# A change to a kernel

A Trainium2 kernel in raw Bass. Each change is traced through the code before it is run; then its result is given, and at the end why.

## The inputs

From the reference program:

~~~python
D_MODEL = 1024
BATCH = 1
SEQ = 1024
DEPTH = 1
A_HEADS = 4
A_QK_DIM = 64
A_WIDTH = A_HEADS * 2 * A_QK_DIM
Q_BLOCK = 128
N_BUCKETS = 32
MAX_DISTANCE = 128
B_HEADS = 4
B_HEAD_DIM = 64
B_WIDTH = B_HEADS * B_HEAD_DIM
B_DECAY_LORA = 64
B_AAA_LORA = 64
B_GATE_LORA = 128
B_LNX_EPS = 64e-5
C_GROUPS = 4
C_GROUP_DIM = 64
C_WIDTH = C_GROUPS * C_GROUP_DIM
CHUNK = 128
A_COLS = 3 * A_WIDTH
B_COLS = 3 * B_WIDTH + B_DECAY_LORA + B_AAA_LORA + B_GATE_LORA
C_COLS = 2 * C_WIDTH
IN_COLS = A_COLS + B_COLS + C_COLS
MIX_WIDTH = A_WIDTH + B_WIDTH + C_WIDTH
N_EXPERTS = 64
TOP_K = 8
N_GROUPS = 8
TOPK_GROUPS = 4
EXPERTS_PER_GROUP = N_EXPERTS // N_GROUPS
D_EXPERT = 256
D_SHARED = 256
ROUTED_SCALE = 2.5
EXPERT_BLOCK = 256
RMS_EPS = 1e-6
kernel_name = 'hybrid_diffattn_rwkv7_gmlp_moe_block'
~~~

The reference program's inputs, by name, type and shape:

~~~text
x: float32 [1, 1024, 1024]
c: float32 [1, 1024]
w_ada: float32 [1, 1024, 6144]
b_ada: float32 [1, 6144]
norm_pre_mix: float32 [1, 1024]
norm_post_mix: float32 [1, 1024]
norm_pre_ffn: float32 [1, 1024]
norm_post_ffn: float32 [1, 1024]
w_in: float32 [1, 1024, 3072]
w_out: float32 [1, 1024, 1024]
rel_bias_table: float32 [32, 4]
diff_lambda: float32 [1, 4, 64]
diff_subln: float32 [1, 128]
rwkv_mu: float32 [1, 1024]
rwkv_w0: float32 [1, 256]
rwkv_w2: float32 [1, 64, 256]
rwkv_a0: float32 [1, 256]
rwkv_a2: float32 [1, 64, 256]
rwkv_g2: float32 [1, 128, 256]
rwkv_k_k: float32 [1, 256]
rwkv_k_a: float32 [1, 256]
rwkv_r_k: float32 [1, 4, 64]
rwkv_lnx_g: float32 [1, 256]
rwkv_lnx_b: float32 [1, 256]
gmlp_ln_g: float32 [1, 256]
gmlp_ln_b: float32 [1, 256]
gmlp_w_s: float32 [1, 4, 128, 128]
gmlp_b_s: float32 [1, 4, 128]
router_w: float32 [1, 1024, 64]
router_bias: float32 [1, 64]
exp_w1: float32 [1, 64, 1024, 256]
exp_w3: float32 [1, 64, 1024, 256]
exp_w2: float32 [1, 64, 256, 1024]
shared_w1: float32 [1, 1024, 256]
shared_w3: float32 [1, 1024, 256]
shared_w2: float32 [1, 256, 1024]
~~~

## The kernel

This version passes the check below. Parts that the changes do not touch are left out, as marked.

~~~python
import concourse.bass as bass
from concourse import mybir
from contextlib import ExitStack
import math
import numpy as np
F32 = mybir.dt.float32
F32R = mybir.dt.float32r
ALU = mybir.AluOpType
ACT = mybir.ActivationFunctionType
AX = mybir.AxisListType
P = 128
D = 1024
S = 1024
NT = S // P
# ... lines 15 to 31 left out
class Steps:
    def __init__(self, eng, sem):
        self.eng, self.sem, self.n = eng, sem, 0
# ... lines 35 to 38 left out
    def restart(self):
        self.eng.sem_inc(self.sem, 1)
        self.eng.sem_clear(self.sem)
        self.n = 0
def project(nc, io, dr, keep):
# ... lines 44 to 50 left out
    with ExitStack() as ctx:
        sb = lambda n, s, dt=F32: ctx.enter_context(nc.sbuf_tensor(n, s, dt))
        spent = keep["spent"]
        def sem(n):
            spent.append(ctx.enter_context(nc.semaphore(n)))
            return spent[-1]
        hT = [sb(f"hT_{n}", [P, KC, S], F32R) for n in ("high", "low")]
        hT_at = (nc.sbuf_base + 31) // 32 * 32 - 2 * KC * S * 4
        w_at = hT_at + 2 * KC * S * 4
# ... lines 60 to 72 left out
        bank = [ctx.enter_context(nc.psum_tensor(f"pbank{n}", [P, BANK], F32)) for n in range(8)]
# ... lines 74 to 100 left out
        x_rstd, xn_ready, x_mm, hT_high, hT_low = sem("x_rstd"), [sem(f"xn_ready{b}") for b in range(2)], sem("x_mm"), sem("hT_high_done"), sem("hT_low_done")
# ... lines 102 to 114 left out
        block = ctx.enter_context(nc.Block())
        @block.sync
        def _(sp):
# ... lines 118 to 146 left out
            sp.wait_ge(x_mm, 2 * KC)
# ... lines 148 to 166 left out
            for h in range(AH):
                src = bass.AP(by_dist.tensor, h * P * 3 * P + P - 1, [[3 * P - 1, P], [1, 2 * P]])
# ... lines 169 to 175 left out
        def _(pool):
# ... lines 177 to 189 left out
            pool.wait_ge(x_mm, KC)
# ... lines 191 to 200 left out
        def _(act):
# ... lines 202 to 205 left out
            def split(g, i):
                act.wait_ge(w_in[g % 2][i], g // 2 * 16 + 16)
                act.copy(w_high[g % 2][:, pieces[i], :], w_raw[g % 2][:, pieces[i], :]).then_inc(high_done, 1)
# ... lines 209 to 215 left out
            for i in range(4):
                split(0, i)
# ... lines 218 to 223 left out
            for b in range(2):
                for k in range(KC):
                    if b == 0:
                        act.wait_ge(mod_ready, 1 + k // 4)
                    act.wait_ge(x_mm, b * KC + k + 1)
# ... lines 229 to 239 left out
            def evacuate(u):
# ... lines 241 to 245 left out
                if g == Z:
                    act.copy(z[:, n, :], src[:]).then_inc(proj_read, 1)
                elif g == V:
# ... lines 249 to 254 left out
                    act.copy(keep["v"][:, n, :], src[:]).then_inc(proj_read, 1)
                else:
# ... lines 257 to 263 left out
                    else:
                        act.copy(dst, src[:]).then_inc(proj_read, 1)
            for u in range(6 * UNITS):
                g, n = u // UNITS, u % UNITS
                if n % 2 == 1 and g < 5:
                    if g >= 1 and n == 1:
                        act.wait_ge(proj_mm, g * UNITS)
                    split(g + 1, n // 2)
# ... lines 272 to 282 left out
        def _(dve):
            step = Steps(dve, dve_step)
            tt, ts, stt = dve.tensor_tensor, dve.tensor_scalar, dve.scalar_tensor_tensor
# ... lines 286 to 294 left out
            step.then(ts(e_col[:], e_col[:], 1.0, None, ALU.add))
            step.then(dve.reciprocal(e_col[:], e_col[:]))
            step.then(tt(cond[:], c, e_col[:], ALU.mult))
            def ada_add(part, k, src):
                a = acc[part % 2][:]
                if k == 0:
                    q = ts(a, src, cond[:, 0:1], None, ALU.mult)
# ... lines 302 to 305 left out
            def ada_first_add(n, cs, k):
                a, src = acc[0][:, cs], ada_first[k][:, cs]
                dve.wait_ge(ada_in[n][k], 16)
                if k == 0:
                    q = ts(a, src, cond[:, 0:1], None, ALU.mult)
# ... lines 311 to 331 left out
            for b in range(2):
                for k in range(KC):
                    if b == 0 and k == KC - 1:
                        dve.wait_ge(x_rstd, 2)
                        for t in range(4, NT):
                            ts(x[t], x[t], xs[:, 2, t:t + 1], None, ALU.mult).then_inc(xn_ready[1], 1)
# ... lines 338 to 342 left out
                    else:
                        step.then(ts(zt[:], h_bank(b, k)[:], scale[:, k:k + 1], shift[:, k:k + 1], ALU.mult, ALU.add))
# ... lines 345 to 349 left out
            def gelu_arg(t):
                dve.wait_ge(proj_read, t + 1)
                step.then(tt(zt[:], z[:, t, :], z[:, t, :], ALU.mult))
                step.then(ts(zt[:], zt[:], GELU_3, GELU_1, ALU.mult, ALU.add))
                step.then(tt(zt[:], zt[:], z[:, t, :], ALU.mult))
                ts(zt[:], zt[:], -80.0, None, ALU.max).then_inc(arg_ready, 1)
            def gelu(t):
                v = z[:, t, CW:2 * CW]
                dve.wait_ge(e_ready, t + 1)
                step.then(ts(zt[:], zt[:], 1.0, None, ALU.add))
# ... lines 360 to 362 left out
                step.then(ts(st[:, 1:2], st[:, 0:1], -1.0 / CW, None, ALU.mult))
                ts(v, v, st[:, 1:2], None, ALU.add).then_inc(var_in, 1)
# ... lines 365 to 417 left out
            def bias_of(h):
                dve.wait_ge(bias_mm, h + 1)
                step.then(dve.tensor_copy(st[:, 0:1], ps_s[:, 0:1]))
                ts(bias_rows[:, h, :], ps_s[:, 0:3 * P], st[:, 0:1], None, ALU.subtract).then_inc(bias_rows_ready, 1)
# ... lines 422 to 434 left out
        def _(pe):
# ... lines 436 to 449 left out
            def transpose_x(b, k):
# ... lines 451 to 455 left out
                q.then_inc(x_mm, 1)
# ... lines 457 to 535 left out
def attend(nc, io, dr, keep):
    with ExitStack() as ctx:
        sb = lambda n, s: ctx.enter_context(nc.sbuf_tensor(n, s, F32))
        cleared, keep["spent"] = keep["spent"], []
        spent = keep["spent"]
        def sem(n):
            spent.append(ctx.enter_context(nc.semaphore(n)))
            return spent[-1]
# ... lines 544 to 546 left out
        p = [[sb(f"p{b}{m}", [P, (S, S // 2)[b]]) for m in range(2)] for b in range(2)]
        attn = [sb(f"attn{b}", [P, (S, S // 2)[b]]) for b in range(2)]
# ... lines 549 to 552 left out
        ps_long = ctx.enter_context(nc.psum_tensor("ps_long", [P, 2, S], F32))
        ps_short = ctx.enter_context(nc.psum_tensor("ps_short", [P, 2, S // 2], F32))
        ps_s = (ps_long, ps_short)
        ps_t, ps_o = (ctx.enter_context(nc.psum_tensor(n, [P, BANK], F32)) for n in ("ps_attnT", "ps_o"))
# ... lines 557 to 567 left out
        block = ctx.enter_context(nc.Block())
# ... lines 569 to 586 left out
        def _(act):
# ... lines 588 to 598 left out
            def copy_half(i, x):
# ... lines 600 to 603 left out
                act.copy(aT[i % 2][:, a:z, :], ps_t[:, 0:(z - a) * P].rearrange("p (a n) -> p a n", n=P)).then_inc(t_read, 1)
# ... lines 605 to 624 left out
        def _(dve):
            step = Steps(dve, dve_step)
            tt, ts, stt = dve.tensor_tensor, dve.tensor_scalar, dve.scalar_tensor_tensor
# ... lines 628 to 639 left out
            def lambdas():
# ... lines 641 to 645 left out
                step.then(ts(gain[:], gain[:], 1.0 - LAMBDA_INIT, None, ALU.mult))
                dve.wait_ge(lam_exp, 1)
                step.then(tt(lam[:, 0:1], lam[:, 3:4], lam[:, 2:3], ALU.subtract))
                step.then(ts(lam[:, 0:1], lam[:, 0:1], -LAMBDA_INIT, None, ALU.add))
# ... lines 650 to 712 left out
class Chunk:
    def __init__(self, sb, j):
# ... lines 715 to 725 left out
        self.ys, self.yq, self.yo = f("y", BW), f("y_sq", BW), f("y_out", BW)
# ... lines 727 to 737 left out
def rwkv(nc, io, dr, keep):
    HALF = math.exp(-0.5)
    with ExitStack() as ctx:
        sb = lambda n, s: ctx.enter_context(nc.sbuf_tensor(n, s, F32))
        cleared, keep["spent"] = keep["spent"], []
        spent = keep["spent"]
        def sem(n):
            spent.append(ctx.enter_context(nc.semaphore(n)))
            return spent[-1]
        bank = [ctx.enter_context(nc.psum_tensor(f"bank{n}", [P, BANK], F32)) for n in range(8)]
# ... lines 748 to 763 left out
        y_out = [sem(f"y_out{j}") for j in range(2)]
# ... lines 765 to 772 left out
        ta_mm, taT_ready, U_mm, U_ready, state_mm, state_ready, Y_mm, y_copy, y_var, y_rstd, y_ready = (sem(n) for n in (
            "ta_mm", "taT_ready", "U_mm", "U_ready", "state_mm", "state_ready", "Y_mm", "y_copy", "y_var", "y_rstd", "y_ready"))
# ... lines 775 to 791 left out
        at_mm = lambda c, k, e: (c * 7 + k) * 2 + e + 1
# ... lines 793 to 797 left out
        block = ctx.enter_context(nc.Block())
        @block.sync
        def _(sp):
            sp.wait_ge(keep["rwkv_in"], 16 * 14)
            sp.sem_inc(ready, 1)
            def store(c):
                sp.wait_ge(y_ready, c + 1)
                sp.dma_start(dr["ymix"][c * P:(c + 1) * P, AW:AW + BW], chunk[c % 2].yo[:]).then_inc(y_out[c % 2], 16)
# ... lines 806 to 808 left out
            for t in range(2):
                sp.wait_ge(y_out[t], 16)
# ... lines 811 to 814 left out
            for j in range(2):
                sp.wait_ge(y_out[j], 16 * NT // 2)
        @block.gpsimd
        def _(pool):
# ... lines 819 to 832 left out
            def bonus_value(c):
                w = chunk[c % 2]
                pool.wait_ge(bonus, c + 1)
                if c >= 2:
                    pool.wait_ge(y_ready, c - 1)
# ... lines 838 to 849 left out
        def _(act):
# ... lines 851 to 856 left out
            def copy_pow(c, k, e):
                dst = (pow2, pow4, pow8, None, pow2, pow4)[k]
                act.wait_ge(inv_mm, at_mm(c, k, e))
                if k in (2, 5):
                    q = act.copy(dst[:, e, 0], copies(e)[:, 0:2 * SUB].rearrange("p (h n) -> p h n", h=2))
                else:
                    q = act.copy(dst[:, e], copies(e)[:, 0:4 * SUB].rearrange("p (a h n) -> p a h n", a=2, h=2))
                if k == 4:
                    q = act.copy(rhs_half(chunk[c % 2], e), rhs_sums(e))
                q.then_inc(inv_copy, 1)
            def copy_taT(c):
                act.wait_ge(ta_mm, c + 1)
                act.copy(chunk[c % 2].taT[:], pair(bank[7][:, 2 * P:4 * P])).then_inc(taT_ready, 1)
# ... lines 870 to 882 left out
            def copy_ops(c):
                w = chunk[c % 2]
                act.wait_ge(ops_mm, c + 1)
                act.copy(arT_of[c % 3][:], bank[4][:].rearrange("p (a b n) -> p a b n", a=2, b=2))
                act.copy(w.bkT[:], bank[5][:].rearrange("p (a b n) -> p a b n", a=2, b=2)).then_inc(opsT_ready, 1)
            def copy_y(c):
                act.wait_ge(Y_mm, c + 1)
                if c >= 2:
                    act.wait_ge(y_ready, c - 1)
                act.copy(chunk[c % 2].ys[:], bank[7][:, 0:BW]).then_inc(y_copy, 1)
# ... lines 893 to 900 left out
            def new_state(c, u):
# ... lines 902 to 906 left out
                for e in range(2):
                    q = act.copy(new[half(e), :, e, :], Sx[(i + 1) % 2][half(e)])
# ... lines 909 to 914 left out
            def lr_sigmoid(c):
                act.wait_ge(lr_args, c + 1)
                act.copy(chunk[c % 2].lr[:, 0:64], mixed[c][:, 3 * BW + 64:3 * BW + 128])
                sigmoid(chunk[c % 2].lr[:, 64:256], lr_sig)
            def copy_lrT(c):
                act.wait_ge(lr_mm, c + 1)
                act.copy(chunk[c % 2].lrT[:], bank[6][:, 0:2 * P]).then_inc(lrT_ready, 1)
            def copy_gate(c):
                act.wait_ge(lora_mm, c + 1)
                if c >= 6:
                    act.wait_ge(y_ready, c - 5)
                act.copy(gate[c % 6][:], bank[7][:, 0:BW]).then_inc(g_ready, 1)
            def copy_X(c):
# ... lines 928 to 930 left out
                act.copy(chunk[c % 2].rhs[:, 1, :], bank[7][:, BW:2 * BW]).then_inc(X_ready, 1)
# ... lines 932 to 989 left out
        def _(dve):
            step = Steps(dve, dve_step)
            tt, ts, stt = dve.tensor_tensor, dve.tensor_scalar, dve.scalar_tensor_tensor
# ... lines 993 to 998 left out
            dve.sem_inc(state_ready, 1)
            dve.wait_ge(ready, 1)
            def add(c, k, e):
                w = chunk[c % 2]
                dst, src = (w.inv[:, heads(e), :], sums(e)) if k < 4 else (rhs_half(w, e), rhs_sums(e))
                dve.wait_ge(inv_mm, at_mm(c, k, e))
                tt(dst, dst, src, ALU.add).then_inc(inv_add, 1)
            def lr_arguments(c):
# ... lines 1007 to 1009 left out
                ts(w.lr[:, 64:128], p[:, 3 * BW:3 * BW + 64], 2.0, -80.0, ALU.mult, ALU.max)
                ts(w.lr[:, 128:256], p[:, 3 * BW + 128:], -80.0, None, ALU.max).then_inc(lr_args, 1)
# ... lines 1012 to 1015 left out
            def wa_argument(c):
# ... lines 1017 to 1019 left out
                ts(w.wa[:], w.wa[:], -80.0, None, ALU.max).then_inc(wa_ready, 1)
# ... lines 1021 to 1025 left out
            def kk_sum(c):
# ... lines 1027 to 1029 left out
                ts(s[:, 0, :], s[:, 0, :], 1e-24, None, ALU.max).then_inc(kk_ss, 1)
# ... lines 1031 to 1100 left out
            def y_final(c):
# ... lines 1102 to 1106 left out
                if c >= 2:
                    dve.wait_ge(y_out[c % 2], c // 2 * 16)
                tt(w.yo[:], w.ys[:], w.vb[:], ALU.add).then_inc(y_ready, 1)
# ... lines 1110 to 1365 left out
                    state(c - 1, 1)
                    Y(c - 1)
                if here(c + 2):
                    transpose_lr(c + 2)
                if here(c + 1):
                    grams(c + 1)
                if here(c + 2):
                    lora(c + 2)
                if here(c):
                    inverse(c, 5, 1)
                    inverse(c, 6, 0)
                if here(c + 1):
                    A(c + 1)
                    X(c + 1)
                if here(c):
                    inverse(c, 6, 1)
E, F, TOP_K, NG, TOPK_GROUPS = 64, 256, 8, 8, 4
EG = E // NG
# ... lines 1384 to 1390 stand in the diff
W_OUT_AT, RWKV_AT, BIAS_AT = 191 * 1024, 171 * 1024, 202 * 1024
SLOTS_AT = 20640
XG_AT = [118944, 118944 + 4352, 165536, 165536 + 4352]
LISTS = S // P
DROP = -3.0e38
class RouteLane:
    def __init__(self, sb, bank, j):
        f = lambda n, *s: sb(f"{n}{j}", [P, *s])
        self.t0, self.t1, self.p0, self.p1 = bank[4 * j:4 * j + 4]
        self.ym, self.x, self.x2, self.h2, self.ysh = (f(n, D) for n in ("ymix_tile", "x_in", "x2_tile", "h2_tile", "y_shared"))
        self.yT = None if j == 0 else f("ymixT", KC, P)
        self.h2T = f("h2T", KC, P)
        self.sq = f("squares", D) if j == 0 else None
        self.h2T_high = None if j == 0 else sb("h2T_high1", [P, KC, P], F32R)
        self.st = f("norm_stats", 8)
        self.sc, self.bi, self.cand, self.left, self.sel, self.rw = (f(n, E) for n in (
            "scores", "biased", "candidates", "left", "selected", "route_w"))
# ... lines 1408 to 1410 left out
        self.dest = sb(f"list_dest{j}", [P, TOP_K], mybir.dt.int32)
        self.sg, self.acts, self.aT = f("sh_sig", F), f("sh_act", F), f("sh_actT", FC, P)
def norm_route_experts(nc, io, dr, keep, out):
    with ExitStack() as ctx:
        ends = {}
        def sb(n, s, dt=F32):
            made = ctx.enter_context(nc.sbuf_tensor(n, s, dt))
            ends[n] = nc.sbuf_base
            return made
        sem = lambda n: ctx.enter_context(nc.semaphore(n))
        cleared = keep["spent"]
        banks = ctx.enter_context(nc.psum_tensor("rbank", [P, 8, BANK], F32))
        bank = [banks[:, n, :] for n in range(8)]
        ident, upper, w_out, seen, tab, lists = (keep[n] for n in ("ident", "upper", "w_out", "seen", "tab", "list_ids"))
# ... lines 1425 to 1431 left out
        ones, strict, before = sb("ones", [P, P]), sb("strict", [P, P]), sb("group_before", [P, NG, NG])
# ... lines 1433 to 1447 left out
        thr, iota_b, slot_step, iota_c, empty = sb("thresholds", [E, 8]), sb("iota_b", [P, NB]), sb("slot_step", [E, P]), sb("iota_c", [P, 1]), sb("empty_row", [P, 1])
        cnt, more, nblk, end, ind, nbc = sb("counts", [E, 1]), sb("more", [E, 8]), sb("n_blocks", [E, 1]), sb("end", [E, 1]), sb("ended", [E, NB]), sb("nbc", [E, P])
        row_f, row, list_rows = sb("list_row_f", [P, 1]), sb("list_row", [P, 1], mybir.dt.int32), sb("list_rows", [P, P])
        ps_a, ps_b, ps_c = lane[0].t0, lane[0].t1, lane[1].t0
# ... lines 1452 to 1455 left out
        ym_in, acc_out, idx, idx_ready = keep["ym_in"], keep["acc_out"], keep["idx"], keep["idx_ready"]
        yT_high, yT_low, wo_high, wo_low, ws_high, ws_low, h2T_cast, h2T_low = (sem(n) for n in (
            "r_yT_high", "r_yT_low", "r_wo_high", "r_wo_low", "r_ws_high", "r_ws_low", "r_h2T_high", "r_h2T_low"))
        half_mm, yT_mm, proj_mm, up_mm, hT_mm, pos_mm, route_mm, aT_mm, down_mm = (sem(n) for n in (
# ... lines 1460 to 1464 left out
        sched_mm, sched_sums, sched_ends, row_ready, rows_in, rows_T, tab_done = (sem(n) for n in (
            "s_mm", "s_sums", "s_ends", "s_row_ready", "s_rows_in", "s_rows_T", "s_tab"))
        wt_done, first_in = sem("r_weights"), sem("s_first_in")
        first = sb("first_list", [P, 1])
        w13_in, xg_in = keep["w13_in"], keep["xg_in"]
        keep["x2_out"], keep["tab_done"], keep["rbank"] = x2_out, tab_done, banks
        stage = experts(nc, io, dr, keep, out, ctx)
# ... lines 1472 to 1478 left out
        PIECES = [(which, slice(half * KC // 2, (half + 1) * KC // 2)) for which in range(2) for half in range(2)]
        block = ctx.enter_context(nc.Block())
        @block.sync
        def _(sp):
# ... lines 1483 to 1500 left out
            sp.dma_start(dr["h2"][S:S + P, 0:D], lane[0].ysh[:]).then_inc(zero_out, 16)
            sp.dma_start(dr["h2"][S:S + P, D:], lane[0].ysh[:, 0:E]).then_inc(zero_out, 16)
            sp.dma_start(dr["acc"][S:S + P, :], lane[0].ysh[:]).then_inc(zero_out, 16)
            sp.dma_start(dr["lists"], io["c_lists"]).then_inc(lists_in, 16)
            for r in range(-1, NT + 2):
# ... lines 1506 to 1509 left out
                if r == NT:
                    for j in range(2):
                        sp.wait_ge(lists_out[j], nth(NT) * TOP_K)
                    sp.dma_start(first[:], dr["lists"][0:1, :].rearrange("r p -> p r")).then_inc(first_in, 16)
# ... lines 1514 to 1538 left out
        def _(pool):
# ... lines 1540 to 1544 left out
            for t in range(NT):
                w = lane[t % 2]
                pool.wait_ge(pos_done, t + 1)
                for n in range(TOP_K):
                    pool.indirect_dma_start(flat, bass.IndirectOffsetOnAxis(ap=w.dest[:, n:n + 1], axis=0), ids[:, t:t + 1], None).then_inc(lists_out[t % 2], 16)
# ... lines 1550 to 1554 left out
            pool.indirect_dma_start(list_rows[:], None, dr["lists"], bass.IndirectOffsetOnAxis(ap=row[:], axis=0)).then_inc(rows_in, 16)
# ... lines 1556 to 1561 left out
            for n in range(4):
                pool.wait_ge(idx_ready, n + 1)
                pool.indirect_dma_start(keep["xg"][n][:], None, dr["h2"], bass.IndirectOffsetOnAxis(ap=idx[n][:, 1:2], axis=0),
                                         bounds_check=S - 1, oob_is_err=False).then_inc(xg_in[n], 16)
            stage["gpsimd"](pool)
        @block.scalar
        def _(act):
# ... lines 1569 to 1571 left out
            def y_cast(t):
                w, high = lane[t % 2], y_parts(t)[0]
                act.wait_ge(yT_mm, t + 1)
                act.copy(high[:, 0:4, :], k4(w.t0[:]))
                act.copy(high[:, 4:8, :], k4(w.t1[:])).then_inc(yT_high, 1)
# ... lines 1577 to 1593 left out
            def h_copy(t):
                w = lane[t % 2]
                act.wait_ge(hT_mm, t + 1)
                if t >= 2:
                    act.wait_ge(up_mm, t - 1)
                act.copy(w.h2T[:, 0:4, :], k4(w.t0[:]))
                act.copy(w.h2T[:, 4:8, :], k4(w.t1[:])).then_inc(h2T_done, 1)
            def h_cast(t):
                act.wait_ge(h2T_done, t + 1)
                act.copy(h2T_s[t % 2][0][:], lane[t % 2].h2T[:]).then_inc(h2T_cast, 1)
# ... lines 1604 to 1613 left out
            def shared_out(t):
# ... lines 1615 to 1619 left out
                for n, src in enumerate((w.p0, w.p1)):
                    act.wait_ge(down_mm, 2 * t + n + 1)
                    act.copy(w.ysh[:, n * BANK:(n + 1) * BANK], src[:]).then_inc(ysh_done, 1)
            def split_first():
                act.wait_ge(w13_in[0], 64)
                for which, k in PIECES:
                    act.copy(stage["w13_s"][0][0][:, which, k], stage["w13"][:, 0, which, k]).then_inc(stage["w_high"], 1)
            y_cast(0)
            for k in range(KC):
                act.copy(w_out_s[0][:, k, :], w_out[:, k, :]).then_inc(wo_high, 1)
            y_cast(1)
            for r in range(-1, NT - 2):
# ... lines 1632 to 1645 left out
                if r == 0:
                    act.wait_ge(weights_in, 16 * 4)
                    for which, k in PIECES:
                        act.copy(ws13_s[0][:, which, k], ws13[:, which, k]).then_inc(ws_high, 1)
# ... lines 1650 to 1672 left out
        def _(dve):
            step = Steps(dve, dve_step)
            tt, ts, stt = dve.tensor_tensor, dve.tensor_scalar, dve.scalar_tensor_tensor
# ... lines 1676 to 1713 left out
            def shared_arg(t):
                w = lane[t % 2]
                dve.wait_ge(up_mm, t + 1)
                ts(w.sg[:], w.p1[:, 0:F], -80.0, None, ALU.max).then_inc(arg_done, 1)
# ... lines 1718 to 1730 left out
            def logits(t):
                w = lane[t % 2]
                dve.wait_ge(route_mm, t + 1)
                ts(w.sc[:], w.t1[:, 0:E], -80.0, None, ALU.max).then_inc(logit_done, 1)
            def score_groups(t):
                w = lane[t % 2]
                dve.wait_ge(exp_done, t + 1)
                step.then(ts(w.sc[:], w.sc[:], 1.0, None, ALU.add))
# ... lines 1739 to 1744 left out
            def choose(t):
# ... lines 1746 to 1752 left out
                step.then(ts(w.gr[:], w.gr[:], TOPK_GROUPS - 0.5, None, ALU.is_lt))
                step.then(ts(w.gs[:], w.gr[:], -NEG, NEG, ALU.mult, ALU.add))
# ... lines 1755 to 1760 left out
                ts(w.sel[:], w.left[:], DROP, None, ALU.is_equal).then_inc(sel_done, 1)
            def weigh(t):
# ... lines 1763 to 1766 left out
                step.then(ts(w.ws[:, 1:2], w.ws[:, 0:1], 1e-20, None, ALU.add))
# ... lines 1768 to 1770 left out
                ts(w.wt[:], w.rw[:], w.ws[:, 2:3], ROUTED_SCALE, ALU.mult, ALU.mult).then_inc(wt_done, 1)
            def places(t):
# ... lines 1773 to 1778 left out
                step.then(dve.max(w.top[:], w.left[:]))
                step.then(tt(seen[:], seen[:], w.sel[:], ALU.add))
                ts(w.dest[:], w.top[:], -1.0, None, ALU.add).then_inc(pos_done, 1)
            def block_counts():
                dve.wait_ge(sched_mm, 1)
                step.then(dve.tensor_copy(cnt[:], ps_a[0:E, 0:1]))
                step.then(ts(more[:], thr[:], cnt[:], None, ALU.is_lt))
                step.then(dve.tensor_reduce(nblk[:], more[:], AX.X, ALU.add))
                dve.tensor_copy(nbc[:], nblk[:].to_broadcast([E, P])).then_inc(sched_sums, 1)
            def block_ends():
                dve.wait_ge(sched_mm, 2)
                step.then(dve.tensor_copy(end[:], ps_b[0:E, 0:1]))
                ts(ind[:], iota_b[0:E, :], end[:], None, ALU.is_ge).then_inc(sched_ends, 1)
            def block_rows():
                dve.wait_ge(sched_mm, 3)
                step.then(stt(row_f[:], ps_b[:, 2 * E:2 * E + 1], float(LISTS), iota_c[:], ALU.mult, ALU.add))
                step.then(tt(row_f[:], row_f[:], ps_b[:, 2 * E + 1:2 * E + 2], ALU.subtract))
                ts(row[:], row_f[:], float(E * LISTS), None, ALU.min).then_inc(row_ready, 1)
# ... lines 1797 to 1804 stand in the diff
                step.then(dve.tensor_copy(lists[:, 0:P], ps_c[:, 0:P]))
                for j in range(1, 4):
                    dve.tensor_copy(idx[j][:, 1:2], lists[:, j:j + 1]).then_inc(idx_ready, 1)
            def first_row():
                dve.wait_ge(first_in, 16)
                dve.tensor_copy(idx[0][:, 1:2], first[:]).then_inc(idx_ready, 1)
            def split_first(pieces):
                for n in pieces:
                    which, k = PIECES[n]
                    dve.wait_ge(stage["w_high"], n + 1)
                    tt(stage["w13_s"][0][1][:, which, k], stage["w13"][:, 0, which, k], stage["w13_s"][0][0][:, which, k],
                       ALU.subtract).then_inc(stage["w_low"], 1)
            y_rest(0)
            for k in range(KC):
                dve.wait_ge(wo_high, k + 1)
                tt(w_out_s[1][:, k, :], w_out[:, k, :], w_out_s[0][:, k, :], ALU.subtract).then_inc(wo_low, 1)
            y_rest(1)
            for r in range(-1, NT - 2):
# ... lines 1823 to 1842 left out
                if r == 0:
                    for n, (which, k) in enumerate(PIECES):
                        dve.wait_ge(ws_high, n + 1)
                        tt(ws13_s[1][:, which, k], ws13[:, which, k], ws13_s[0][:, which, k], ALU.subtract).then_inc(ws_low, 1)
# ... lines 1847 to 1893 left out
        def _(pe):
# ... lines 1895 to 1938 left out
            def up(t, steps):
# ... lines 1940 to 1952 left out
                if steps[-1] == KC - 1:
                    q.then_inc(up_mm, 1)
# ... lines 1955 to 2028 left out
            mm(ps_b[0:E, 0:1], upper[0:E, 0:E], nblk[:], start=True, stop=True).then_inc(sched_mm, 1)
            up(NT - 1, range(4, KC))
            pe.wait_ge(sched_ends, 1)
            mm(ps_b[:, E:2 * E], nbc[:], upper[0:E, 0:E], start=True, stop=True)
            mm(ps_a[:, 0:NB], ones[0:E, :], ind[:], start=True, stop=True)
            mm(ps_b[:, 2 * E:2 * E + 1], ind[:, 0:P], ones[0:E, 0:1], start=True, stop=True)
            mm(ps_b[:, 2 * E + 1:2 * E + 2], ind[:, 0:P], nblk[:], start=True, stop=True)
            mm(ps_a[:, NB:2 * NB], slot_step[:], ind[:], start=True, stop=True).then_inc(sched_mm, 1)
# ... lines 2037 to 2043 left out
def experts(nc, io, dr, keep, out, ctx):
    DE = D + E
    sem = lambda n: ctx.enter_context(nc.semaphore(n))
    ident, tab, lists, tab_done, x2_out = keep["ident"], keep["tab"], keep["list_ids"], keep["tab_done"], keep["x2_out"]
# ... lines 2048 to 2052 left out
    idx, xg, acc_out = keep["idx"], keep["xg"], keep["acc_out"]
# ... lines 2054 to 2059 left out
    small = xg23 + 2 * row + 5 * D * 4
    w13_at = W_OUT_AT - P * 4
    xT = [at("xT_high", [P, KC, P], y1_at + D * 4, F32R), at("xT_low", [P, KC, P], small - D * 4, F32R)]
    w13_s = [[at(f"w13_{n}0", [P, 2, KC, F], w13_at + j * 4 * D * 4, F32R) for j, n in enumerate(("high", "low"))],
             [at("w13_high1", [P, 2, KC, F], half1, F32R), at("w13_low1", [P, 2, KC, F], xg23 + 2 * row, F32R)]]
    y = [at("y_rows0", [P, D], half1 + 4 * D * 4), at("y_rows1", [P, D], y1_at)]
    assert half1 + 5 * D * 4 <= xg23
    aT_s = [at("actT_high", [P, FC, P], w13_at + 8 * D * 4, F32R), keep["actT_low"]]
    wslot = [at(f"slot_w{j}", [P, 1], small + j * 32) for j in range(4)]
    assert small + 4 * 32 <= w13_at and w13_at + 8 * D * 4 + FC * P * 4 < 224 * 1024
    banks = keep["rbank"]
    k8 = lambda x: x.rearrange("p b (k n) -> p (b k) n", k=KC // 2)
    ps_x, ps_y, ps_h = banks[:, 0:2, :], banks[:, 2:4, :], banks[:, 4, :]
    ps_a = banks[:, 5, 0:FC * P].rearrange("p (k n) -> p k n", k=FC)
    list_turns = lists[:, 0:NB // 4 * 4].rearrange("p (n c) -> p c n", c=4)
    held = sem("held")
    w13_in, w2_in = keep["w13_in"], keep["w2_in"]
    w13_ready, w2_ready = sem("w13_ready"), sem("w2_ready")
# ... lines 2078 to 2086 stand in the diff
    acc_post = [nc.alloc_sbuf_tensor_at(f"acc_post{t}", [P, D], F32, offset=W_OUT_AT + t * D * 4) for t in range(NT)]
    squares = [nc.alloc_sbuf_tensor_at(f"acc_squares{n}", [P, D], F32, offset=half1 + n * D * 4) for n in range(2)]
# ... lines 2089 to 2095 stand in the diff
        return eng.value_load(tab[0:1, bass.ds(n, 1)], min_val=0, max_val=E - 1)
    def slot_of(eng, n):
        return eng.value_load(tab[0:1, bass.ds(n + NB, 1)], min_val=0, max_val=SLOTS - 1)
    def sync(sp):
        def load(e, s, turn, after):
            if after is not None:
                sp.wait_ge(w_low, sp.value_load(tab[0:1, bass.ds(after + ENDS4, 1)], min_val=4, max_val=4 * BLOCKS))
            if after is not None or s >= PREFETCHED:
                load_up(sp, io, keep, e, s)
            if after is not None or s:
                before = (s - 1) % SLOTS
                sp.wait_ge(w2_in[before], turn * 32 + (32 if s else 0))
                sp.sem_inc(w2_ready, 1)
            if after is not None:
                sp.wait_ge(d_low, sp.value_load(tab[0:1, bass.ds(after + ENDS, 1)], min_val=1, max_val=BLOCKS))
            if after is not None or s >= PREFETCHED:
                load_down(sp, io, keep, e, s)
            sp.wait_ge(w13_in[s], turn * 64 + 64)
            sp.sem_inc(w13_ready, 1)
        for s in range(SLOTS):
            load(s, s, 0, None)
        sp.wait_ge(tab_done, 1)
        with sp.Fori(1, E // SLOTS) as i:
            for s in range(SLOTS):
                load(i * SLOTS + s, s, i, i * SLOTS + s - SLOTS)
        sp.wait_ge(w2_in[SLOTS - 1], E // SLOTS * 32)
        sp.sem_inc(w2_ready, 1)
        for half in range(2):
            sp.wait_ge(w_low, sp.value_load(tab[0:1, ENDS4 + E - SLOTS + 1 + half:ENDS4 + E - SLOTS + 2 + half], min_val=4, max_val=4 * BLOCKS))
            for t in range(4 * half, 4 * half + 4):
# ... lines 2126 to 2132 stand in the diff
            sp.wait_ge(sums, t + 1)
            sp.dma_start(out[0][t * P:(t + 1) * P, :], x2[t]).then_inc(outs, 16)
        sp.wait_ge(outs, 16 * NT)
# ... lines 2136 to 2179 stand in the diff
        def silu(n):
            act.wait_ge(up_mm, n + 1)
            act.activation(sg[:], ps_h[:, 0:F], ACT.Silu).then_inc(silu_done, 1)
        def y_copy(n, j):
# ... lines 2184 to 2208 stand in the diff
        act.wait_ge(w_low, (nb + 3) // 4 * 16 + 8)
        for t in range(NT):
            act.wait_ge(acc_in[t], 16)
            f_after.then(act.activation(squares[t % 2][:], acc_tile[t][:], ACT.Square, accum_out=f_st[:, t, 0:1]))
            f_after.then(act.activation(f_st[:, t, 1:2], f_st[:, t, 0:1], ACT.Ln, scale=1.0 / D, bias=keep["eps"][:, 0:1]))
            act.activation(f_st[:, t, 2:3], f_st[:, t, 1:2], ACT.Exp, scale=-0.5).then_inc(f_rstd, 1)
    def vector(dve):
# ... lines 2216 to 2225 stand in the diff
                                  ALU.subtract).then_inc(w_low, 2)
# ... lines 2227 to 2234 stand in the diff
            dve.wait_ge(x_copied, n + 1)
            dve.tensor_tensor(xT[1][:], k8(ps_x), xT[0][:], ALU.subtract).then_inc(x_low, 1)
        def activate(n, j):
# ... lines 2238 to 2256 stand in the diff
        dve.wait_ge(keep["post_in"], 16)
        def times_post(t):
            dve.wait_ge(acc_in[t], 16)
            dve.tensor_tensor(acc_post[t][:], acc_tile[t][:], post[:], ALU.mult).then_inc(posted, 1)
        times_post(0)
        for t in range(NT):
            if t + 1 < NT:
                times_post(t + 1)
            dve.wait_ge(keep["x2_in"][t // 4], 64)
            dve.wait_ge(posted, t + 1)
            dve.wait_ge(f_rstd, t + 1)
            dve.scalar_tensor_tensor(x2[t], acc_post[t][:], f_st[:, t, 2:3], x2[t], ALU.mult, ALU.add).then_inc(sums, 1)
    def tensor(pe):
        pe.wait_ge(tab_done, 1)
        nb = n_blocks(pe)
        pe.sem_inc(dn_mm, 1)
        def x_transpose(n, j, turn):
            pe.wait_ge(xg_in[j], turn * 16 + 16)
            for k in range(KC):
                q = pe.transpose(ps_x[:, k // 4, (k % 4) * P:(k % 4 + 1) * P], xg[j][:, 0:D].rearrange("p (c k) -> p k c", k=KC)[:, k, :], ident[:])
            q.then_inc(x_mm, 1)
        def up(n, par):
            pe.wait_ge(x_copied, n + 1)
            pe.wait_ge(w_high, n * 4 + 4)
            up_pass(n, par, 0, 0)
            pe.wait_ge(w_low, n * 4 + 4)
            up_pass(n, par, 0, 1)
            pe.wait_ge(x_low, n + 1)
            up_pass(n, par, 1, 0).then_inc(up_mm, 1)
        def up_pass(n, par, a, z):
            for k in range(KC):
                q = pe.matmul(ps_h.rearrange("p (a n) -> p a n", a=2), xT[a][:, k, :], w13_s[par][z][:, :, k, :],
                              start=(k + a + z == 0), stop=(k == KC - 1 and a == 1))
            return q
        def down(n):
            pe.wait_ge(y_ready, n + 1)
            pe.wait_ge(d_high, n + 1)
            down_pass(0, 0)
            pe.wait_ge(aT_ready, n + 1)
            down_pass(1, 0)
            pe.wait_ge(d_low, n + 1)
            down_pass(0, 1).then_inc(dn_mm, 1)
# ... lines 2299 to 2305 left out
        pe.wait_ge(idx_ready, 4)
        up(0, 0)
        x_transpose(1, 1, 0)
        with pe.Fori(0, TURNS) as i:
            with pe.If(nb > i * 4):
                for j in range(4):
                    b = i * 4 + j
                    pe.wait_ge(act_ready, b + 1)
                    for k in range(FC):
                        q = pe.transpose(ps_a[:, k, :], sg[:].rearrange("p (c k) -> p k c", k=FC)[:, k, :], ident[:])
                    q.then_inc(at_mm, 1)
# ... lines 2317 to 2321 left out
def load_up(eng, io, keep, e, s):
    w13 = keep["w_experts"][:, s, 0:2 * KC * F].rearrange("p (a k f) -> p a k f", a=2, k=KC)
    for which, name in enumerate(("exp_w1", "exp_w3")):
        view = io[name][0].rearrange("e (p k) f -> e p k f", p=P)[bass.ds(e, 1)].squeeze(0)
        for half in range(2):
            k = slice(half * KC // 2, (half + 1) * KC // 2)
            eng.dma_start(w13[:, which, k], view[:, k, :]).then_inc(keep["w13_in"][s], 16)
def load_down(eng, io, keep, e, s):
    w2 = keep["w_experts"][:, s, 2 * KC * F:].rearrange("p (k d) -> p k d", k=FC)
    view = io["exp_w2"][0].rearrange("e (p k) d -> e p k d", p=P)[bass.ds(e, 1)].squeeze(0)
    for half in range(FC):
        eng.dma_start(w2[:, half], view[:, half, :]).then_inc(keep["w2_in"][s], 16)
def t5_buckets(n):
    exact = N_BUCKETS // 2
    nf = np.maximum(n, 1).astype(np.float32)
    large = exact + (np.log(nf / exact) / math.log(MAX_DISTANCE / exact) * (N_BUCKETS - exact)).astype(np.int32)
    return np.where(n < exact, n, np.minimum(large, N_BUCKETS - 1))
def constants():
# ... lines 2340 to 2349 left out
    return {
# ... lines 2351 to 2359 left out
        "c_thresholds": f(np.broadcast_to([-1] + [P * n for n in range(1, S // P)], (E, 8))),
        "c_iota_b": f(np.arange(NB)[None, :]),
# ... lines 2362 to 2365 left out
        "c_empty": f(S + np.arange(P)[:, None]),
        "c_lists": f(np.broadcast_to(S + np.arange(P)[None, :], (E * LISTS + 1, P))),
        "c_list_at": f(np.arange(E)[None, :] * S + 1),
        "c_halves": f(-math.exp(-0.5) * np.concatenate([s < SUB, s >= SUB], 1)),
    }
def build(nc, io, out, dr):
    with ExitStack() as ctx:
        sb = lambda n, s: ctx.enter_context(nc.sbuf_tensor(n, s, F32))
        w2_high = ctx.enter_context(nc.sbuf_tensor("w2_high", [P, FC, D], F32R))
        keep = {"spent": [], "w2_high": w2_high, "ident": sb("ident", [P, P])}
        keep["upper_at"] = nc.sbuf_base
        keep["upper"] = sb("upper", [P, P])
        keep["eps"] = sb("eps", [P, 4])
        with ExitStack() as qkv:
            for n, s in (("qT", [P, AH, S]), ("kT", [P, AH, S]), ("v", [P, NT, AW])):
                keep[n] = qkv.enter_context(nc.sbuf_tensor(n, s, F32))
            keep["bias"] = nc.alloc_sbuf_tensor_at("bias", [P, AH, 2 * P], F32, offset=BIAS_AT)
            project(nc, io, dr, keep)
            keep["rwkv_in"] = ctx.enter_context(nc.semaphore("rwkv_in"))
            at, keep["rwkv"] = RWKV_AT, {}
            for n, s in (("wa0", [P, 2 * BW]), ("k_k", [P, BW]), ("k_a", [P, BW]), ("r_k", [P, BW]), ("lnx_g", [P, BW]),
                         ("lnx_b", [P, BW]), ("wa2", [P, 2 * BW]), ("g2", [P, BW]), ("mask4", [P, 4, SUB]), ("masks", [P, 4, SUB]), ("cum_m", [P, P]),
                         ("halves_m", [P, 2])):
                keep["rwkv"][n] = nc.alloc_sbuf_tensor_at(n, s, F32, offset=at)
                at += 4 * math.prod(s[1:])
            keep["mixed"] = [nc.alloc_sbuf_tensor_at(f"p_mixed{j}", [P, B_COLS], F32, offset=MIXED_AT + j * B_COLS * 4) for j in range(NT)]
            attend(nc, io, dr, keep)
        for n, s in (("seen", [P, E]), ("list_ids", [P, NB])):
            keep[n] = sb(n, s)
# ... lines 2395 to 2401 stand in the diff
        keep["idx"] = [ctx.enter_context(nc.sbuf_tensor(f"idx{j}", [P, 2], mybir.dt.int32)) for j in range(4)]
        keep["xg_in"], keep["acc_out"] = ([ctx.enter_context(nc.semaphore(f"{n}{j}")) for j in range(m)] for n, m in (("xg_in", 4), ("acc_out", 2)))
        keep["xg"] = [nc.alloc_sbuf_tensor_at(f"gathered{j}", [P, D + E], F32, offset=XG_AT[j]) for j in range(4)]
        for n in ("w13_in", "w2_in"):
            keep[n] = [ctx.enter_context(nc.semaphore(f"{n}{s}")) for s in range(SLOTS)]
        keep["w_out"] = nc.alloc_sbuf_tensor_at("w_out", [P, KC, D], F32, offset=W_OUT_AT)
        rwkv(nc, io, dr, keep)
        keep["post_in"], keep["x2_in"] = ctx.enter_context(nc.semaphore("post_in")), [ctx.enter_context(nc.semaphore(f"x2_kept_in{n}")) for n in range(2)]
        slots_at = (nc.sbuf_base + 31) // 32 * 32
        assert slots_at <= SLOTS_AT
        free_at, slots_at = slots_at, SLOTS_AT
        keep["w_experts"] = nc.alloc_sbuf_tensor_at("w_experts", [P, SLOTS, 3 * KC * F], F32, offset=slots_at)
        keep["parts_at"] = slots_at
        assert slots_at + SLOTS * 3 * KC * F * 4 <= XG_AT[0]
        keep["post2"] = nc.alloc_sbuf_tensor_at("post2", [P, D], F32, offset=slots_at + (3 * KC + 2 * KC) * F * 4)
        keep["x2"] = [nc.alloc_sbuf_tensor_at(f"x2_kept{half}", [P, 4, D], F32, offset=slots_at + (1 + half) * 3 * KC * F * 4) for half in range(2)]
        keep["acc_at"] = [slots_at + n * D * 4 for n in (0, 1, 2, 3, 4, 5, 11, 16, 17)]
        with nc.sbuf_tensor("w_prefetched", [P, (SLOTS_AT - free_at) // 4 + PREFETCHED * 3 * KC * F], F32):
# ... lines 2420 to 2425 left out
def kernel(**inputs):
# ... lines 2427 to 2433 left out
    out = nc.dram_tensor("out_x", (1, S, D), F32, kind="ExternalOutput").ap()
    dr = {
        "rows": nc.dram_tensor("rows", (1, 6 * D), F32).ap(),
        "mixed": nc.dram_tensor("mixed", (S, B_COLS), F32).ap(),
        "bias_by_dist": nc.dram_tensor("bias_by_dist", (AH, P, 3 * P), F32).ap(),
        "x2": nc.dram_tensor("x2", (S, D), F32).ap(),
        "h2": nc.dram_tensor("h2", (S + P, D + E), F32).ap(),
        "lists": nc.dram_tensor("lists", (E * LISTS + 1, P), F32).ap(),
        "acc": nc.dram_tensor("acc", (S + P, D), F32).ap(),
        "ymix": nc.dram_tensor("ymix", (S, D), F32).ap(),
# ... lines 2444 to 2447 left out
~~~

## The check

Each version is built for the chip and then run in the instruction-level simulator with its race detector on. The run must end, and the outputs must be finite and agree with the reference within bounds. A version can fail by a data race, a semaphore race, a deadlock, NaN or inf, wrong values, a read of memory that it has not written, or a refusal by the build. The simulator fills memory that was never written with NaN and refuses most reads of bytes that still belong to an earlier tile.

## Change 1, to the kernel above

~~~diff
--- before.py
+++ after.py
@@ -1384,7 +1384,7 @@
 FC = F // P
 ROUTED_SCALE = 2.5
 BLOCKS = E + (S * TOP_K - E) // P
-NB = BLOCKS + 6
+NB = BLOCKS + 9
 SLOTS, PREFETCHED = 4, 2
 MIXED_AT = 111 * 1024
 YMIX_AT = 165536
@@ -1797,8 +1797,9 @@
                 e_raw, slot = (ps_a[:, n * NB:(n + 1) * NB] for n in range(2))
                 ts(tab[0:1, 0:NB], e_raw[0:1, :], E - 1.0, None, ALU.min)
                 dve.tensor_copy(tab[0:1, NB:2 * NB], slot[0:1, :])
-                dve.tensor_copy(tab[0:1, 2 * NB:2 * NB + E], ps_b[0:1, E:2 * E])
-                ts(tab[0:1, 2 * NB + E:2 * NB + 2 * E], ps_b[0:1, E:2 * E], 4.0, None, ALU.mult).then_inc(tab_done, 1)
+                dve.memset(tab[0:1, 2 * NB:2 * NB + 1], 0)
+                dve.tensor_copy(tab[0:1, 2 * NB + 1:2 * NB + 1 + E], ps_b[0:1, E:2 * E])
+                ts(tab[0:1, 2 * NB + 1 + E:2 * NB + 1 + 2 * E], ps_b[0:1, E:2 * E], 4.0, None, ALU.mult).then_inc(tab_done, 1)
                 step.then(dve.tensor_copy(lists[:, P:NB], empty[:].to_broadcast([P, NB - P])))
             def first_rows():
                 dve.wait_ge(rows_T, 1)
@@ -2078,9 +2079,10 @@
     w_high, w_low, x_low = sem("w_high"), sem("w_low"), sem("x_low")
     aT_high, d_high, d_low = sem("aT_high"), sem("d_high"), sem("d_low")
     xg_in, idx_ready = keep["xg_in"], keep["idx_ready"]
-    x_mm, x_copied, xw_ready, up_mm, silu_done, act_ready, at_mm, aT_ready, dn_mm, y_ready, y_out, y_free = (
+    x_mm, x_copied, xw_ready, up_mm, silu_done, act_ready, at_mm, aT_ready, dn_mm, y_ready, y_free = (
         sem(n) for n in ("x_mm", "x_copied", "xw_ready", "up_mm", "silu_done", "act_ready",
-                         "at_mm", "aT_ready", "dn_mm", "y_ready", "e_y_out", "e_y_free"))
+                         "at_mm", "aT_ready", "dn_mm", "y_ready", "e_y_free"))
+    y_out = [sem(f"e_y_out{j}") for j in range(2)]
     TURNS = (BLOCKS + 3) // 4
     post, x2 = keep["post2"], [keep["x2"][t // 4][:, t % 4, :] for t in range(NT)]
     acc_tile = [nc.alloc_sbuf_tensor_at(f"acc_tile{t}", [P, D], F32, offset=keep["acc_at"][t]) for t in range(NT)]
@@ -2089,7 +2091,7 @@
     f_st = nc.alloc_sbuf_tensor_at("f_stats", [P, NT, 3], F32, offset=keep["acc_at"][NT])
     f_step, acc_in = sem("f_act_step"), [sem(f"acc_in{t}") for t in range(NT)]
     f_rstd, posted, sums, outs = sem("f_rstd"), sem("f_posted"), sem("f_sums"), sem("f_out")
-    ENDS, ENDS4 = 2 * NB, 2 * NB + E
+    STARTS, ENDS, ENDS4 = 2 * NB, 2 * NB + 1, 2 * NB + 1 + E
     def n_blocks(eng):
         return eng.value_load(tab[0:1, ENDS + E - 1:ENDS + E], min_val=E, max_val=BLOCKS)
     def expert_of(eng, n):
@@ -2126,7 +2128,10 @@
                 sp.dma_start(keep["x2"][half][:, t % 4, :], dr["x2"][t * P:(t + 1) * P, :]).then_inc(keep["x2_in"][half], 16)
         sp.wait_ge(d_low, sp.value_load(tab[0:1, ENDS + E - SLOTS + 1:ENDS + E - SLOTS + 2], min_val=1, max_val=BLOCKS))
         sp.dma_start(keep["post2"][:], dr["rows"][:, 5 * D:6 * D].partition_broadcast(P)).then_inc(keep["post_in"], 16)
-        sp.wait_ge(y_out, n_blocks(sp) * 16)
+        nb = n_blocks(sp)
+        sp.wait_ge(y_out[0], (nb + 1) // 2 * 16)
+        sp.sem_inc(held, 1)
+        sp.wait_ge(y_out[1], nb // 2 * 16)
         for t in range(NT):
             sp.dma_start(acc_tile[t][:], dr["acc"][t * P:(t + 1) * P, :]).then_inc(acc_in[t], 16)
         for t in range(NT):
@@ -2136,44 +2141,47 @@
     def gpsimd(pool):
         pool.wait_ge(tab_done, 1)
         nb = n_blocks(pool)
-        pool.sem_inc(y_free, 3)
+        pool.sem_inc(y_free, 2)
         def gather(n, j):
+            pool.wait_ge(x_mm, n - 3)
+            pool.wait_ge(xw_ready, n - 3)
             pool.wait_ge(idx_ready, n + 1)
             pool.sem_inc(held, 1)
             pool.indirect_dma_start(xg[j][:], None, dr["h2"], bass.IndirectOffsetOnAxis(ap=idx[j][:, 1:2], axis=0),
                                      bounds_check=S - 1, oob_is_err=False).then_inc(xg_in[j], 16)
         for j in range(2):
             pool.wait_ge(acc_out[j], 8 * NT)
+        gather(4, 0)
         with pool.Fori(0, TURNS) as i:
             with pool.If(nb > i * 4):
                 for j in range(4):
                     b = i * 4 + j
-                    pool.wait_ge(x_mm, b + 1)
-                    pool.wait_ge(xw_ready, b + 1)
-                    gather(b + 4, j)
+                    gather(b + 5, (j + 1) % 4)
+                    first_of = pool.value_load(tab[0:1, bass.ds(expert_of(pool, b) + STARTS, 1)], min_val=0, max_val=BLOCKS)
+                    pool.wait_ge(y_out[j % 2], (i * 2 + j // 2) * 16)
+                    pool.sem_inc(y_free, 1)
                     pool.wait_ge(y_ready, b + 2)
                     pool.sem_inc(held, 1)
-                    pool.wait_ge(y_out, b * 16)
-                    pool.sem_inc(y_free, 1)
+                    pool.wait_ge(y_out[(j + 1) % 2], (first_of + j % 2) // 2 * 16)
                     pool.indirect_dma_start(dr["acc"], bass.IndirectOffsetOnAxis(ap=idx[j][:, 0:1], axis=0), y[j % 2][:], None,
-                                            bounds_check=S - 1, oob_is_err=False, compute_op=ALU.add).then_inc(y_out, 16)
-        pool.wait_ge(y_out, (nb + 3) // 4 * 64)
+                                            bounds_check=S - 1, oob_is_err=False, compute_op=ALU.add).then_inc(y_out[j % 2], 16)
+        for j in range(2):
+            pool.wait_ge(y_out[j], (nb + 3) // 4 * 32)
     def scalar(act):
         act.wait_ge(tab_done, 1)
         nb = n_blocks(act)
-        def x_copy(n, j):
+        def x_copy(n, j, e):
             act.wait_ge(x_mm, n + 1)
             act.copy(xT[0][:], k8(ps_x)).then_inc(x_copied, 1)
-            act.copy(wslot[j][:], xg[j][:, bass.ds(expert_of(act, n) + D, 1)]).then_inc(xw_ready, 1)
-        def split(n, par, which):
-            e, w = expert_of(act, n), slot_of(act, n)
+            act.copy(wslot[j][:], xg[j][:, bass.ds(e + D, 1)]).then_inc(xw_ready, 1)
+        def split(par, which, e, w):
             act.wait_ge(w13_ready, e + 1)
             for a in which:
                 act.copy(w13_s[par][0][:, a], w13[:, bass.ds(w, 1), a].squeeze(1)).then_inc(w_high, 2)
-        def down_operands(n):
+        def act_high(n):
             act.wait_ge(at_mm, n + 1)
             act.copy(aT_s[0][:], ps_a).then_inc(aT_high, 1)
-            e, w = expert_of(act, n), slot_of(act, n)
+        def down_high(n, e, w):
             act.wait_ge(w2_ready, e + 1)
             act.wait_ge(dn_mm, n + 1)
             act.copy(w2_s[0][:], w2[:, bass.ds(w, 1)].squeeze(1)).then_inc(d_high, 1)
@@ -2184,25 +2192,32 @@
             act.wait_ge(y_free, n + 3)
             act.wait_ge(dn_mm, n + 2)
             act.copy(y[j % 2][:].rearrange("p (b n) -> p b n", b=2), ps_y).then_inc(y_ready, 1)
-        x_copy(0, 0)
+        first = [(expert_of(act, n), slot_of(act, n)) for n in range(3)]
+        x_copy(0, 0, first[0][0])
         act.wait_ge(x2_out[1], 8 * NT)
-        split(1, 1, range(2))
+        split(1, range(2), *first[1])
         act.wait_ge(acc_out[0], 8 * NT)
         silu(0)
-        x_copy(1, 1)
-        split(2, 0, range(1))
+        x_copy(1, 1, first[1][0])
+        split(0, range(1), *first[2])
         act.wait_ge(acc_out[1], 8 * NT)
         with act.Fori(0, TURNS) as i:
             with act.If(nb > i * 4):
+                block_of = {n: (expert_of(act, i * 4 + n), slot_of(act, i * 4 + n)) for n in (0, 2, 3)}
                 for j in range(4):
                     b = i * 4 + j
-                    down_operands(b)
+                    act_high(b)
+                    down_high(b, *block_of[j])
                     y_copy(b - 1, (j + 3) % 4)
-                    split(b + 2, j % 2, range(1, 2))
+                    split(j % 2, range(1, 2), *block_of[j + 2])
+                    if j == 0:
+                        block_of[1] = expert_of(act, i * 4 + 1), slot_of(act, i * 4 + 1)
+                    else:
+                        block_of[j + 3] = expert_of(act, b + 3), slot_of(act, b + 3)
                     act.wait_ge(act_ready, b + 1)
                     silu(b + 1)
-                    x_copy(b + 2, (j + 2) % 4)
-                    split(b + 3, (j + 1) % 2, range(1))
+                    x_copy(b + 2, (j + 2) % 4, block_of[j + 2][0])
+                    split((j + 1) % 2, range(1), *block_of[j + 3])
         y_copy((nb + 3) // 4 * 4 - 1, 3)
         load_exp_and_ln(nc, act)
         f_after = Steps(act, f_step)
@@ -2216,10 +2231,9 @@
         dve.wait_ge(tab_done, 1)
         nb = n_blocks(dve)
         def indices(i, j):
-            dve.wait_ge(y_free, i * 4 + j + 1)
-            dve.tensor_copy(idx[j][:], list_turns[:, j, bass.ds(i, 2)]).then_inc(idx_ready, 1)
-        def split_rest(n, par, which):
-            w = slot_of(dve, n)
+            dve.wait_ge(y_free, i * 4 + j + 2)
+            dve.tensor_copy(idx[(j + 1) % 4][:], list_turns[:, (j + 1) % 4, bass.ds(i + (j + 1) // 4, 2)]).then_inc(idx_ready, 1)
+        def split_rest(n, par, which, w):
             for a in which:
                 dve.wait_ge(w_high, n * 4 + 2 * a + 2)
                 dve.tensor_tensor(w13_s[par][1][:, a], w13[:, bass.ds(w, 1), a].squeeze(1), w13_s[par][0][:, a],
@@ -2227,8 +2241,7 @@
         def act_rest(n):
             dve.wait_ge(aT_high, n + 1)
             dve.tensor_tensor(aT_s[1][:], ps_a, aT_s[0][:], ALU.subtract).then_inc(aT_ready, 1)
-        def down_rest(n):
-            w = slot_of(dve, n)
+        def down_rest(n, w):
             dve.wait_ge(d_high, n + 1)
             dve.tensor_tensor(w2_s[1][:], w2[:, bass.ds(w, 1)].squeeze(1), w2_s[0][:], ALU.subtract).then_inc(d_low, 1)
         def x_rest(n):
@@ -2238,19 +2251,23 @@
             dve.wait_ge(silu_done, n + 1)
             dve.wait_ge(xw_ready, n + 1)
             dve.scalar_tensor_tensor(sg[:], sg[:], wslot[j][:], ps_h[:, F:2 * F], ALU.mult, ALU.mult).then_inc(act_ready, 1)
+        dve.tensor_copy(idx[0][:], list_turns[:, 0, 0:2]).then_inc(idx_ready, 1)
         x_rest(0)
-        split_rest(1, 1, range(2))
+        split_rest(1, 1, range(2), slot_of(dve, 1))
         activate(0, 0)
         x_rest(1)
         with dve.Fori(0, TURNS) as i:
             with dve.If(nb > i * 4):
+                slots = {n: slot_of(dve, i * 4 + n) for n in (2, 0)}
                 for j in range(4):
                     b = i * 4 + j
-                    split_rest(b + 2, j % 2, range(1))
+                    split_rest(b + 2, j % 2, range(1), slots[j + 2])
                     act_rest(b)
                     indices(i, j)
-                    down_rest(b)
-                    split_rest(b + 2, j % 2, range(1, 2))
+                    down_rest(b, slots[j])
+                    for n in (1, 3) if j == 0 else (j + 3,) if j < 3 else ():
+                        slots[n] = slot_of(dve, i * 4 + n)
+                    split_rest(b + 2, j % 2, range(1, 2), slots[j + 2])
                     activate(b + 1, (j + 1) % 4)
                     x_rest(b + 2)
         dve.wait_ge(y_ready, (nb + 3) // 4 * 4 + 1)
@@ -2395,7 +2412,7 @@
         second_half = (nc.sbuf_base - keep["upper_at"]) // 4
         sb("actT_low_end", [P, P])
         keep["actT_low"] = nc.alloc_sbuf_tensor_at("actT_low", [P, FC, second_half], F32R, offset=keep["upper_at"])[:, :, 0:P]
-        keep["tab"] = ctx.enter_context(nc.sbuf_tensor("tab", [1, 2 * NB + 2 * E], mybir.dt.int32))
+        keep["tab"] = ctx.enter_context(nc.sbuf_tensor("tab", [1, 2 * NB + 1 + 2 * E], mybir.dt.int32))
         keep["ym_in"] = [ctx.enter_context(nc.semaphore(f"ymix_in{j}")) for j in range(2)]
         keep["ymix_first"] = [nc.alloc_sbuf_tensor_at(f"ymix_first{j}", [P, D], F32, offset=YMIX_AT + j * D * 4) for j in range(2)]
         keep["idx_ready"] = ctx.enter_context(nc.semaphore("idx_ready"))
~~~

### Trace

**Step 1: the hunks in order.**
- `NB` goes from BLOCKS+6 to BLOCKS+9. BLOCKS = 64 + 8128//128 = 127, so it goes from 133 to 136.
- Table writer: a zero word goes in at 2*NB, and both end tables move up by one.
- `y_out` becomes two semaphores, one per block parity.
- `STARTS`, `ENDS` and `ENDS4` are renumbered.
- `sync`: the final wait is split over both `y_out`.
- `gpsimd`: `y_free` is seeded with 2, `gather(4, 0)` goes before the loop, `gather(b + 5, (j + 1) % 4)` goes inside it, and the scatter waits on `first_of`.
- `scalar`: expert and slot values are loaded earlier and passed in.
- `vector`: there is a new copy into `idx[0]` ahead of `x_rest(0)`, `indices` fills `idx[(j+1)%4]`, and slots are loaded earlier.
- `tab` grows by one word, beside the six that the larger `NB` adds.

**Step 2: sizes.** `ps_a` holds 2*136 = 272 columns, below 512 fp32 in a bank. `list_turns` has 136/4 = 34 turns. The last `indices`, i=31 and j=3, reads `bass.ds(32, 2)`, which is turns 32 and 33 and in range. `lists[:, P:NB]` fills 8 columns with the empty row. The highest expert index is b+3 = 130. The last `ENDS4` entry sits at 2*NB+2*E, inside a tab of 2*NB+1+2*E words.

**Step 3: the table.** `STARTS` + e reads the zero word for e=0 and end[e-1] otherwise. The memset and both copies precede the `ts` that carries `tab_done`. All three are DVE writes to disjoint words. The completion order of neighbouring DVE instructions rests on the queue, which the Trainium skill calls strict FIFO. The new memset is followed by the copy and the incrementing `ts`.

**Step 4: are scatters of different experts kept apart?** Before scatter b, `pool.wait_ge(y_out[j % 2], (i * 2 + j // 2) * 16)` demands b//2 completed scatters of its own parity. For the other parity, even b needs first_of//2 odd blocks and odd b needs (first_of+1)//2 even blocks. With b=5 and first_of=5, `y_out[0]` must reach 48, meaning blocks 0, 2 and 4. With first_of=4 it must reach 32, so block 4 may still fly, but it serves the same expert and has other tokens. Each semaphore has one scatter in flight, so no threshold is met by mixed increments. Accumulates in flight on the same bytes would lose data by the Trainium skill's DMA page, but the rows differ here. Several in-flight scatters into disjoint rows also occur in the list-building loop.

**Step 5: y buffers.** `y_copy(b-1)` waits for `y_free` b+2. The seed is 2 and pool trip k brings it to k+3, so trip b-1 is needed, which waited for scatter b-3. That was the last user of that y buffer. `y_copy(-1)` needs 2, the seed. This closes.

**Step 6: can it deadlock?** Pool trip b needs `idx_ready` b+6, from `indices` of trip b. That needs `y_free` b+2, given in pool trip b-1 before its `y_ready` wait. Counts: four from the routing part, one new copy (5), then trip 0 gives 6. `gather(4, 0)` needs 5. `x_mm` and `xw_ready` at b+2 concern block b+1, whose `x_copy` is in ACT trip b-1. Pool then waits for `y_ready` b+2 from ACT trip b+1, which needs gathers only up to b+3, issued at trip b-2. No cycle appears.

**Step 7: final waits.** `sync` waits for (nb+1)//2 and nb//2 scatters. For nb=127 that is 64 and 63. Pool waits 32 per turn, with two scatters per parity in a turn. Both match.

**Step 8: scalar and vector values.** ACT trip j=0 uses 0 and 2, loads 1, and uses 3. Trip j=1 uses 1 and 3, then loads 4. Trip j=3 uses 3 and 5, then loads 6. DVE uses 2 and 0, loads 1 and 3, then 4 and 5. Each key exists before use. The number of live registers cannot be judged from these lines.

**Step 9: reuse of idx in the loop.** `idx[j]` column 0 of block b is overwritten by `indices` of trip b+3, which waits for `y_free` b+5. Pool trip b+2 has then seen scatter b complete. Column 1 served gather b+4. DVE passed `x_rest(b+4)` in trip b+2, and `x_copied` follows `x_mm`, which follows `xg_in`. For `idx[1]` at trip 0, `x_rest(1)` lies before the loop. These close.

**Step 10: the new first copy.** `dve.tensor_copy(idx[0][:], list_turns[:, 0, 0:2])` writes both columns of `idx[0]`. Who still reads column 1? The routing part's Pool loop issues `pool.indirect_dma_start(keep["xg"][n][:], None, dr["h2"], ... idx[n][:, 1:2] ...)` for n=0 after `idx_ready` 1, on `xg_in[0]`. Does DVE wait for that gather? `vector` begins with `dve.wait_ge(tab_done, 1)`, which DVE raised itself, then `n_blocks`, then this copy. The `x_rest(0)` wait on `x_copied`, the first printed one that implies `xg_in[0]`, comes after it. In the old order every write of `idx[0]` in the stage came after `x_rest(0)`.

**Step 11: is there another path?** `first_rows` waits for `rows_T`, which follows `rows_in`, but Pool issues that gather before gather 0, so it proves nothing about gather 0. `split_first` waits for `w_high`, which ACT raises after `w13_in[0]`, again unrelated. `y_free` is not waited on here, and its seed would show issue only. DVE lines 1847 to 1893 are left out and could hold a wait; none is printed. Without one, the gather may read block 4's indices instead of block 0's, so the write and the read are unordered.

**Step 12: weighing.** Counts, ring distances and parity thresholds hold. The one open place is the early overwrite of `idx[0]` while gather 0 may still read it. In practice gather 0 could usually be done, but a race detector looks for the order, and no printed line gives it. The forecast is a data race on `idx[0]`, with doubt left by the omitted DVE lines.

Verdict before the run: it fails with a data race (chance of passing: 40 in 100).

### Result

The version failed with a data race.

~~~text
RaceCondition: Single-core race (core 0)
WRITE(idx0) without proper synchronization with prior op READ(idx0) that updates xg_in0 to 16, but this WRITE only waited on xg_in0 >= 0.
Prior Instruction I-8765 :  PL DMACopy out=[dt.float32@gathered0_4436_set:[[1088, 128], [1, 1088]]] in=[dt.float32@h2_set:[[1088, 1152], [1, 1088]], dt.int32@idx0_set+1:[[2, 128], [1, 1]], R[Pool_val_1023_8763]] queue=qPoolDynamic mode=Copy oob_is_err=False cce_op=AluOpType.bypass single_packet=False ant_dge_precooked=False  update:S[xg_in0]+=16
Current Instruction I-10760 : DVE TensorCopy out=[dt.int32@idx0_set:[[2, 128], [1, 2]]] in=[dt.float32@list_ids_set:[[136, 128], [4, 2]]]  update:S[idx_ready]++1
~~~

## Trying a fix

Step 10 found it: the `WRITE(idx0)` is DVE's new `dve.tensor_copy(idx[0][:], list_turns[:, 0, 0:2])`, and the prior read is gather 0, whose `xg_in0` update to 16 DVE has not awaited. Placed after `x_rest(0)`, the copy inherits that wait through `x_copied` and `x_mm`.

~~~diff
--- before.py
+++ after.py
@@ -2252,6 +2252,6 @@
             dve.wait_ge(xw_ready, n + 1)
             dve.scalar_tensor_tensor(sg[:], sg[:], wslot[j][:], ps_h[:, F:2 * F], ALU.mult, ALU.mult).then_inc(act_ready, 1)
+        x_rest(0)
         dve.tensor_copy(idx[0][:], list_turns[:, 0, 0:2]).then_inc(idx_ready, 1)
-        x_rest(0)
         split_rest(1, 1, range(2), slot_of(dve, 1))
         activate(0, 0)
~~~

`x_rest(0)` waits for `x_copied` 1, which follows `x_mm` 1 and PE's wait for `xg_in[0]` 16, so the copy follows the read. Counts stay the same. `gather(4, 0)` now gets `idx_ready` 5 after block 0's `x_rest`, and it needs `x_mm` 1 anyway, so no cycle arises. The other three index tiles are already rewritten after their `x_rest`. The remaining risk is a hidden fault in the overlapping scatters. Chance of passing: 85 in 100.

The patched version passed the check.

The run confirms that the moved copy closes the race and that no second fault shows; the patched version was not run on a chip. The patch cures the fault. It holds the copy back until block 0's `x_copied` as well as gather 0. The chain through `xg_in[0]` rests on PE's first transpose call, which is left out, so that link was a guess. A direct `dve.wait_ge(xg_in[0], 16)` before the copy is another place to mend.

## Why change 1 failed

An index tile may be overwritten only once the DMA that reads its indices is known to be done. The rule comes from the message and agrees with the Trainium skill's DMA page, where only the full semaphore count shows a DMA finished. Before the change, `indices(0, 0)` was the first write of `idx[0]` in the stage, inside the loop and after `x_rest(0)`. A chip is exposed too: engines run unsynchronised, so an overtaken gather could fetch block 4's rows for block 0. How often the copy would win is not run.

The trace in hindsight. The forecast was right. Step 10 decided it by asking who still reads column 1 of `idx[0]`, and step 11 ruled out the other printed paths. Both depended on left-out DVE lines, which might have held a wait; the message settles that they held none for this gather. Recounted, and holding: BLOCKS 127, NB 136, 34 turns, `idx_ready` at 4+1+1 = 6 after trip 0, and `y_free` at b+2 before `indices` of trip b. Step 12's "could usually be done" is a guess about timing. Step 8 left the register count open, and the build of this version settles that it fitted. The patched version passed with the parity thresholds of steps 4 to 7 unchanged.

To carry over. When a write to an index tile is moved earlier, list the DMAs issued by then, those of an earlier stage included, that may still read what the write covers. Then check that a wait implying their completion stands before the write on the writing engine.
